# A change to a kernel

A Trainium2 kernel in Tile. Each change is traced through the code before it is run; then its result is given, and at the end why.

## The inputs

From the reference program:

~~~python
D_MODEL = 2048
BATCH = 1
SEQ = 512
DEPTH = 2
EXPAND = 2
D_INNER = EXPAND * D_MODEL
CONV_K = 4
EPS = 1e-6
LRU_WIDTH = D_INNER // 2
LRU_BLOCKS = 16
LRU_BLOCK = LRU_WIDTH // LRU_BLOCKS
LRU_C = 8.0
MLSTM_WIDTH = D_INNER - LRU_WIDTH
MLSTM_HEADS = 4
MLSTM_DV = MLSTM_WIDTH // MLSTM_HEADS
MLSTM_DQK = MLSTM_DV // 2
MLSTM_CHUNK = 64
MLSTM_GATE_IN = MLSTM_HEADS * (2 * MLSTM_DQK + MLSTM_DV)
EVEN_IN = LRU_WIDTH + MLSTM_WIDTH + D_INNER
SSD_HEADDIM = 64
SSD_HEADS = D_INNER // SSD_HEADDIM
SSD_GROUPS = 8
SSD_HPG = SSD_HEADS // SSD_GROUPS
SSD_STATE = 128
SSD_CHUNK = 128
SSD_CONV_DIM = D_INNER + 2 * SSD_GROUPS * SSD_STATE
SSD_IN = D_INNER + SSD_CONV_DIM + SSD_HEADS
N_EVEN = (DEPTH + 1) // 2
N_ODD = DEPTH // 2
kernel_name = "hybrid_rglru_mlstm_ssd_trunk"
~~~

The reference program's inputs, by name, type and shape:

~~~text
x: float32 [1, 512, 2048]
e_norm: float32 [1, 2048]
e_w_in: float32 [1, 2048, 8192]
e_conv_l_w: float32 [1, 4, 2048]
e_conv_l_b: float32 [1, 2048]
e_lru_wa: float32 [1, 16, 128, 128]
e_lru_ba: float32 [1, 2048]
e_lru_wx: float32 [1, 16, 128, 128]
e_lru_bx: float32 [1, 2048]
e_lru_lam: float32 [1, 2048]
e_conv_m_w: float32 [1, 4, 2048]
e_conv_m_b: float32 [1, 2048]
e_w_q: float32 [1, 4, 512, 256]
e_w_k: float32 [1, 4, 512, 256]
e_w_v: float32 [1, 4, 512, 512]
e_w_o: float32 [1, 4, 512, 512]
e_w_if: float32 [1, 4096, 8]
e_b_if: float32 [1, 8]
e_m_norm: float32 [1, 4, 512]
e_w_out: float32 [1, 4096, 2048]
o_norm: float32 [1, 2048]
o_w_in: float32 [1, 2048, 10304]
o_conv_w: float32 [1, 4, 6144]
o_conv_b: float32 [1, 6144]
o_dt_bias: float32 [1, 64]
o_a_log: float32 [1, 64]
o_d_skip: float32 [1, 64]
o_gnorm: float32 [1, 4096]
o_w_out: float32 [1, 4096, 2048]
final_norm: float32 [2048]
~~~

## The kernel

This version passes the check below.

~~~python
from contextlib import ExitStack
import numpy as np
import concourse.bass as bass
import concourse.tile as tile
from concourse import mybir
from concourse._compat import with_exitstack
F32 = mybir.dt.float32
F32R = mybir.dt.float32r
AF = mybir.ActivationFunctionType
ALU = mybir.AluOpType
PSUM = bass.MemoryType.PSUM
DRAM = bass.MemoryType.DRAM
P = 128
S = 512
D = 2048
KD = D // P
EPS = 1e-6
NH = 4
NG = 8
_W = [
    ("e_norm", 16),
    ("ident", 128), ("mask", 128), ("gsel", 36), ("o_norm", 16), ("f_norm", 16),
    ("cl_w", 64), ("cl_b", 16), ("ba", 16), ("bx", 16), ("lam", 16),
    ("cm_w", 64), ("cm_b", 16), ("m_norm", 16), ("b_i", 1), ("b_f", 1),
    ("oc_w", 192), ("oc_b", 48), ("dskip", 32), ("gnorm", 32),
    ("dt_b", 1), ("a_log", 1),
]
OFF = {}
_o = 0
for _n, _c in _W:
    OFF[_n] = (_o, _c)
    _o += _c
NPAR = _o
LAG = dict(P=6, rs=2, late=3, dtr=15, CB=5, xtr=4, st=3, yo=1, att_rs=3, vtr=2, aitr=12, num=4, pr=3)
QS = [(5, 10)] * (NG - 1) + [(3, 6)]
@with_exitstack
def trunk(ctx, tc, x_t, par, w_in0, w_qkvo, w_lru, w_if, w_out0, w_in1, w_out1, out):
    nc = tc.nc
    v, sc, gp, pe = nc.vector, nc.scalar, nc.gpsimd, nc.tensor
    MUL, ADD, SUB, MAX, MIN = ALU.mult, ALU.add, ALU.subtract, ALU.max, ALU.min
    cst = ctx.enter_context(tc.tile_pool(name="cst", bufs=1))
    wp = ctx.enter_context(tc.tile_pool(name="wp", bufs=3))
    pmm = ctx.enter_context(tc.tile_pool(name="pmm", bufs=3, space=PSUM))
    pax = ctx.enter_context(tc.tile_pool(name="pax", bufs=4, space=PSUM))
    pon = ctx.enter_context(tc.tile_pool(name="pon", bufs=1, space=PSUM))
    dr = ctx.enter_context(tc.tile_pool(name="dr", bufs=1, space=DRAM))
    def dma(o, i):
        return nc.sync.dma_start(o, i)
    prm = cst.tile([P, NPAR], F32, name="prm")
    def pc(name, j=0, n=1):
        o = OFF[name][0] + j
        return prm[:, o:o + n]
    ident = pc("ident", 0, 128)
    mask = pc("mask", 0, 128)
    eps = cst.tile([P, 1], F32, name="eps")
    v.memset(eps, EPS)
    ones_r = cst.tile([P, P], F32R, name="ones_r")
    ones = ones_r.bitcast(F32)
    r_bc = cst.tile([P, S], F32, name="r_bc")
    acc_t = cst.tile([P, KD, S], F32, name="acc")
    acc = [acc_t[:, k] for k in range(KD)]
    xh = [cst.tile([P, S], F32R, name=f"xh{k}") for k in range(KD)]
    xl = [cst.tile([P, S], F32R, name=f"xl{k}") for k in range(KD)]
    xpairs = list(zip(xh, xl))
    raws = [cst.tile([P, S + 3], F32, name=f"raw{i}") for i in range(2)]
    for t in raws:
        v.memset(t[:, 0:3], 0.0)
    raw_i = [0]
    def next_raw():
        raw_i[0] += 1
        return raws[raw_i[0] % len(raws)]
    gens = []
    def spawn(g):
        gens.append([0, g])
        step(gens[-1])
    def step(e):
        try:
            e[0] = next(e[1])
        except StopIteration:
            gens.remove(e)
    def tick():
        for e in list(gens):
            e[0] -= 1
            if e[0] <= 0:
                step(e)
    def drain():
        while gens:
            tick()
    def load_w(src, n=512, dst=None):
        with tc.high_priority(offset=3000):
            raw = wp.tile([P, 512], F32, tag="wraw", name="wraw")
            if dst is None:
                hi = wp.tile([P, 512], F32R, tag="whi", name="whi", bufs=4)
                lo = wp.tile([P, 512], F32R, tag="wlo", name="wlo", bufs=4)
            else:
                hi, lo = dst
            nc.sync.dma_start(raw[:, :n], src)
            sc.copy(hi[:, :n], raw[:, :n])
            v.tensor_tensor(lo[:, :n], raw[:, :n], hi[:, :n].bitcast(F32), op=SUB)
        return hi, lo
    def mm3(ps, w, mov, first, last):
        (wh, wl), (mh, ml) = w, mov
        pe.matmul(ps, wh, mh, start=first, stop=False)
        pe.matmul(ps, wh, ml, start=False, stop=False)
        pe.matmul(ps, wl, mh, start=False, stop=last)
    def proj(ps, chunks, mov):
        n = len(mov)
        i = 0
        for c, src in enumerate(chunks):
            hi, lo = load_w(src)
            for kk in range(4):
                ks = slice(kk * P, (kk + 1) * P)
                mm3(ps, (hi[:, ks], lo[:, ks]), mov[i], i == 0, i == n - 1)
                i += 1
            if c < len(chunks) - 1:
                tick()
    def split(hi, lo, src):
        sc.copy(hi, src)
        v.tensor_tensor(lo, src, hi.bitcast(F32), op=SUB)
    def mmt(name="mm"):
        return pmm.tile([P, S], F32, tag="mm", name=name)
    def axt(name="ax"):
        return pax.tile([P, S], F32, tag="ax", name=name)
    def recip(dst, src, w=S):
        for o in range(0, w, P):
            v.reciprocal(dst[:, o:o + P], src[:, o:o + P])
    def rstd(dst, ssq, n):
        hi, lo = st("rh", F32R), st("rl", F32R)
        split(hi, lo, ssq)
        yield LAG["rs"]
        ps = axt("rs")
        pe.matmul(ps, ones_r, hi, start=True, stop=False)
        pe.matmul(ps, ones_r, lo, start=False, stop=True)
        tmp = st("std")
        sc.activation(tmp, ps, AF.Sqrt, bias=eps, scale=1.0 / n)
        recip(dst, tmp)
    def log1p(dst, e, t1, t2):
        v.tensor_scalar(t1, e, 2.0, None, op0=ADD)
        v.reciprocal(t1, t1)
        v.tensor_tensor(t1, e, t1, op=MUL)
        v.tensor_tensor(t2, t1, t1, op=MUL)
        v.tensor_scalar(dst, t2, 1.0 / 15, 1.0 / 13, op0=MUL, op1=ADD)
        for c in (11, 9, 7, 5, 3, 1):
            v.tensor_tensor(dst, dst, t2, op=MUL)
            v.tensor_scalar(dst, dst, 1.0 / c, None, op0=ADD)
        v.scalar_tensor_tensor(dst, t1, 2.0, dst, op0=MUL, op1=MUL)
    def softplus(dst, x, s, t0, t1, t2):
        v.scalar_tensor_tensor(t0, x, -1.0, x, op0=MUL, op1=MAX)
        sc.activation(t0, t0, AF.Exp, scale=-1.0)
        log1p(dst, t0, t1, t2)
        v.tensor_scalar(t0, x, s, 0.0, op0=MUL, op1=MAX)
        v.tensor_tensor(dst, dst, t0, op=ADD)
    def evac(o, a, b, op):
        with tc.high_priority(offset=1000):
            v.tensor_tensor(o, a, b, op=op)
    def conv(dst, raw, w, b):
        sc.activation(dst, raw[:, 3:3 + S], AF.Identity, bias=b, scale=w[:, 3:4])
        for i in range(3):
            v.scalar_tensor_tensor(dst, raw[:, i:i + S], w[:, i:i + 1], dst, op0=MUL, op1=ADD)
    def prenorm(k, norm):
        sc.mul(xh[k], acc[k], pc(norm, k))
        v.scalar_tensor_tensor(xl[k], acc[k], pc(norm, k), xh[k].bitcast(F32), op0=MUL, op1=SUB)
    def sumsq(src, first, ssq, sq, eng=gp):
        if first:
            sc.activation(ssq, src, AF.Square)
        else:
            sc.activation(sq, src, AF.Square)
            eng.tensor_tensor(ssq, ssq, sq, op=ADD)
    def outproj(w_out, g, ys, js, done=None):
        for j in js:
            ps = mmt("po")
            proj(ps, [w_out[j, g]], ys)
            evac(acc[j], acc[j], ps, ADD)
            if done is not None:
                done(j)
            tick()
    def cols(w, j):
        return [w[j, c] for c in range(4)]
    qd = [dr.tile([2, P, S], F32, name=f"qd{h}") for h in range(NH)]
    kd = [dr.tile([2, P, S], F32, name=f"kd{h}") for h in range(NH)]
    vd = [dr.tile([P, 4, S], F32, name=f"vd{h}") for h in range(NH)]
    od = [dr.tile([4, P, S], F32, name=f"od{h}") for h in range(NH)]
    md = dr.tile([2 * NH, S], F32, name="md")
    pL0 = tc.tile_pool(name="L0", bufs=1)
    L0 = pL0.__enter__()
    sp = [L0, 7]
    def st(name="s", dt=F32):
        return sp[0].tile([P, S], dt, tag="s", name=name, bufs=sp[1])
    nlam = L0.tile([P, 16], F32, name="nlam")
    aiT = L0.tile([P, 16], F32, name="aiT")
    ln = [L0.tile([P, 16], F32, name=f"ln{i}") for i in range(3)]
    n0 = OFF["ident"][0]
    dma(prm[:, :n0], par[:, :n0])
    dma(acc_t[:, 0:1], x_t[:, 0:1])
    dma(acc_t[:, 1:2], x_t[:, 1:2])
    for k in range(2, KD, 2):
        dma(acc_t[:, k:k + 2], x_t[:, k:k + 2])
        if k == 4:
            dma(prm[:, n0:], par[:, n0:])
    for k in range(KD):
        prenorm(k, "e_norm")
    v.tensor_scalar(ones_r, mask, 0.0, 1.0, op0=MUL, op1=ADD)
    ssq0 = [st("ssq0"), st("ssq0b")]
    for k in range(KD):
        sumsq(acc[k], k < 2, ssq0[k % 2], None if k < 2 else st("sq"), gp if k % 2 else v)
    def yslot(name):
        return (L0.tile([P, S], F32R, tag="yh", name=name + "h", bufs=8),
                L0.tile([P, S], F32R, tag="yl", name=name + "l", bufs=8))
    pA = tc.tile_pool(name="A", bufs=1)
    PA = pA.__enter__()
    wif = PA.tile([P, 32, 8], F32, name="wif")
    dma(wif, w_if)
    ps_g = pon.tile([P, S], F32, tag="on", name="ps_g")
    v.memset(ps_g, 0.0)
    gcount = [0]
    def gate_mm(kt, rhs):
        for i in range(4):
            pe.matmul(ps_g[32 * i:32 * i + 8, :], wif[:, kt[i]], rhs[i],
                      start=(gcount[0] == 0), stop=(gcount[0] == 7), tile_position=(0, 32 * i))
        gcount[0] += 1
    for h in range(NH):
        xm, xc = [], []
        for t in range(4):
            j = 4 * h + t
            ps = mmt("xm")
            proj(ps, cols(w_in0, 16 + j), xpairs)
            if j == 0:
                v.tensor_tensor(ssq0[0], ssq0[0], ssq0[1], op=ADD)
                spawn(rstd(r_bc, ssq0[0], D))
                drain()
            raw = next_raw()
            evac(raw[:, 3:], ps, r_bc, MUL)
            m = yslot("xm")
            split(m[0], m[1], raw[:, 3:])
            xm.append(m)
            a = st("ca")
            conv(a, raw, pc("cm_w", 4 * j, 4), pc("cm_b", j))
            s = st("cs")
            sc.activation(s, a, AF.Sigmoid)
            v.tensor_tensor(a, a, s, op=MUL)
            c = yslot("xc")
            split(c[0], c[1], a)
            xc.append(c)
            tick()
            if j == 0:
                softplus(nlam, pc("lam", 0, 16), -1.0, *ln)
                v.tensor_scalar(nlam, nlam, -8.0, None, op0=MUL)
        zm = []
        for t in range(4):
            j = 4 * h + t
            ps = mmt("zm")
            proj(ps, cols(w_in0, 48 + j), xpairs)
            z = PA.tile([P, S], F32, tag="zm", name="zm", bufs=4)
            evac(z, ps, r_bc, MUL)
            s = st("zs")
            sc.activation(s, z, AF.Sigmoid)
            v.scalar_tensor_tensor(z, z, pc("m_norm", j), s, op0=MUL, op1=MUL)
            zm.append(z)
            tick()
        def vgen(vt, h, t):
            yield LAG["vtr"]
            pt = axt("vtr")
            for s in range(4):
                pe.transpose(pt[:, s * P:(s + 1) * P], vt[:, s * P:(s + 1) * P], ident)
            vn = PA.tile([P, 4, P], F32, tag="vn", name="vn", bufs=2)
            sc.copy(vn.rearrange("p a b -> p (a b)"), pt)
            dma(vd[h][:, :, t * P:(t + 1) * P], vn)
        def ggen(kt, rhs):
            yield 2
            gate_mm(kt, rhs)
        vts = []
        for t in range(4):
            ps = mmt("v")
            proj(ps, [w_qkvo[h, 4 + t]], xm)
            vt = PA.tile([P, S], F32, tag="vt", name="vt", bufs=5)
            sc.copy(vt, ps)
            vts.append(vt)
            spawn(vgen(vt, h, t))
            tick()
        spawn(ggen([16 + 4 * h + t for t in range(4)], vts))
        for t in range(4):
            ps = mmt("o")
            proj(ps, [w_qkvo[h, 8 + t]], xm)
            s = st("os")
            sc.activation(s, ps, AF.Sigmoid)
            v.tensor_tensor(zm[t], zm[t], s, op=MUL)
            dma(od[h][t], zm[t])
            tick()
        qk = []
        for t in range(4):
            ps = mmt("qk")
            proj(ps, [w_qkvo[h, t]], xc)
            q = PA.tile([P, S], F32, tag="qk", name="qk", bufs=4)
            if t < 2:
                sc.copy(q, ps)
                dma(qd[h][t], q)
            else:
                sc.activation(q, ps, AF.Copy, scale=1.0 / 16)
                dma(kd[h][t - 2], q)
            qk.append(q)
            tick()
        spawn(ggen([2 * h, 2 * h + 1, 8 + 2 * h, 9 + 2 * h], qk))
    def gates():
        g_s = st("gs")
        sc.copy(g_s, ps_g)
        yield 1
        pg = axt("pg")
        pe.matmul(pg[0:36], pc("gsel", 0, 36), g_s, start=True, stop=True)
        g_i, g_f, g_t0, g_t1, g_t2 = [st(f"g{i}")[0:4] for i in range(5)]
        g_G = st("gG")[0:4]
        v.tensor_scalar(g_i, pg[0:4], pc("b_i")[0:4], None, op0=ADD)
        sc.copy(g_f, pg[32:36])
        v.tensor_scalar(g_f, g_f, pc("b_f")[0:4], None, op0=ADD)
        softplus(g_G, g_f, -1.0, g_t0, g_t1, g_t2)
        for c in range(4):
            cs = slice(c * P, (c + 1) * P)
            v.tensor_tensor_scan(g_t0[:, cs], ones[0:4], g_G[:, cs],
                                 0.0 if c == 0 else g_t0[:, c * P - 1:c * P], op0=MUL, op1=ADD)
        v.tensor_tensor(g_i, g_i, g_t0, op=ADD)
        v.tensor_tensor_scan(g_t1, g_i, g_i, 0.0, op0=MAX, op1=MAX)
        v.tensor_tensor(g_t2, g_t0, g_t1, op=SUB)
        sc.activation(g_t2, g_t2, AF.Exp)
        dma(md[0:NH], g_t1)
        dma(md[NH:2 * NH], g_t2)
        yield LAG["aitr"]
        pt = axt("aitr")
        for s in range(4):
            pe.transpose(pt[:, 4 * s:4 * s + 4], g_i[:, s * P:(s + 1) * P], ident[0:4, 0:4])
        sc.copy(aiT, pt[:, 0:16])
    def lru_tile(j, out_y):
        ps = mmt("xl")
        proj(ps, cols(w_in0, j), xpairs)
        raw = next_raw()
        evac(raw[:, 3:], ps, r_bc, MUL)
        xc = PB.tile([P, S], F32, tag="xc", name="xc", bufs=2)
        conv(xc, raw, pc("cl_w", 4 * j, 4), pc("cl_b", j))
        ch = PB.tile([P, S], F32R, tag="ch", name="ch", bufs=1)
        cl = PB.tile([P, S], F32R, tag="cl", name="cl", bufs=1)
        split(ch, cl, xc)
        tick()
        psz = mmt("zl")
        proj(psz, cols(w_in0, 32 + j), xpairs)
        z = PB.tile([P, S], F32, tag="z", name="z", bufs=1)
        evac(z, psz, r_bc, MUL)
        spawn(lru_gates(j, xc, ch, cl, z, out_y))
        tick()
    def lru_gates(j, xc, ch, cl, z, out_y):
        yield LAG["pr"]
        wh, wl = load_w(w_lru[j], 256)
        pr, pi = axt("pr"), axt("pi")
        for b, pg in ((0, pr), (1, pi)):
            ws = slice(b * P, (b + 1) * P)
            mm3(pg, (wh[:, ws], wl[:, ws]), (ch, cl), True, True)
        r = st("r")
        i = st("i")
        s = st("zs")
        sc.activation(r, pr, AF.Sigmoid, bias=pc("ba", j))
        sc.activation(i, pi, AF.Sigmoid, bias=pc("bx", j))
        sc.activation(s, z, AF.Sigmoid)
        v.tensor_tensor(z, z, s, op=MUL)
        v.tensor_tensor(i, i, xc, op=MUL)
        v.tensor_scalar(r, r, nlam[:, j:j + 1], None, op0=MUL)
        a = st("a")
        sc.activation(a, r, AF.Exp)
        sc.activation(r, r, AF.Tanh, scale=-1.0)
        a2 = st("a2")
        sc.activation(a2, a, AF.Square)
        v.scalar_tensor_tensor(r, a2, 1.0, r, op0=ADD, op1=MUL)
        sc.activation(r, r, AF.Sqrt)
        v.tensor_tensor(i, i, r, op=MUL)
        v.tensor_tensor_scan(r, a, i, 0.0, op0=MUL, op1=ADD)
        v.tensor_tensor(r, r, z, op=MUL)
        y = yslot("yl")
        split(y[0], y[1], r)
        out_y.append(y)
    def attention(h, out_y):
        def at(name):
            return PB.tile([P, S], F32, tag="at", name=name, bufs=6)
        q = [at("q") for _ in range(2)]
        k = [at("k") for _ in range(2)]
        for t in range(2):
            dma(q[t], qd[h][t])
            dma(k[t], kd[h][t])
        M, em = at("M"), at("em")
        dma(M, md[h].partition_broadcast(P))
        dma(em, md[NH + h].partition_broadcast(P))
        yield LAG["P"]
        pt = []
        for j in range(4):
            n = S - j * P
            p = PB.tile([P, n], F32, tag=f"P{j}", name="Pt", bufs=1)
            v.tensor_scalar(p, M[:, j * P:], aiT[:, 4 * j + h:4 * j + h + 1], 0.0, op0=SUB, op1=MAX)
            sc.activation(p, p, AF.Exp, scale=-1.0)
            gp.tensor_tensor(p[:, :P], p[:, :P], mask, op=MUL)
            pt.append(p)
        yield 1
        for j in range(4):
            n = S - j * P
            ps = axt("S")
            for t in range(2):
                pe.matmul(ps[:, :n], k[t][:, j * P:(j + 1) * P], q[t][:, j * P:],
                          start=(t == 0), stop=(t == 1))
            v.tensor_tensor(pt[j], pt[j], ps[:, :n], op=MUL)
            if j == 1:
                yield 1
        psum = st("psum")
        sc.copy(psum, pt[0])
        for j in range(1, 4):
            gp.tensor_tensor(psum[:, j * P:], psum[:, j * P:], pt[j], op=ADD)
        yield LAG["num"]
        hs = []
        for t in range(4):
            pn = axt("num")
            V = PB.tile([P, 4, P], F32, tag="V", name="V", bufs=2)
            dma(V, vd[h][:, :, t * P:(t + 1) * P])
            for j in range(4):
                pe.matmul(pn[:, j * P:], V[:, j], pt[j], start=(j == 0), stop=(j == 3))
            if t == 0:
                pd = axt("den")
                pe.matmul(pd, ones, psum, start=True, stop=True)
                ad = st("ad")
                sc.activation(ad, pd, AF.Abs)
                v.tensor_tensor(em, em, ad, op=MAX)
                recip(em, em)
                ssq = st("ssq")
            hh = at("h")
            v.tensor_tensor(hh, pn, em, op=MUL)
            hs.append(hh)
            sumsq(hh, t == 0, ssq, None if t == 0 else st("sq"))
            yield 1
        yield LAG["att_rs"]
        yield from rstd(ssq, ssq, S)
        for t in range(4):
            og = PB.tile([P, S], F32, tag="og", name="og", bufs=1)
            dma(og, od[h][t])
            v.tensor_tensor(og, og, ssq, op=MUL)
            v.tensor_tensor(hs[t], hs[t], og, op=MUL)
            y = yslot("ym")
            split(y[0], y[1], hs[t])
            out_y.append(y)
    drain()
    pA.__exit__(None, None, None)
    pB = tc.tile_pool(name="B", bufs=1)
    PB = pB.__enter__()
    spawn(gates())
    for g in range(4):
        yl, ym = [], []
        for t in range(4):
            lru_tile(4 * g + t, yl)
            if t == 0:
                spawn(attention(g, ym))
        while len(ym) < 4:
            tick()
        ssq1 = st("ssq1") if g == 3 else None
        def last(j):
            prenorm(j, "o_norm")
            sumsq(acc[j], j == 0, ssq1, None if j == 0 else st("sq"))
        outproj(w_out0, 4 + g, ym, range(KD))
        assert len(yl) == 4
        outproj(w_out0, g, yl, range(KD), done=last if g == 3 else None)
    dad = dr.tile([64, S], F32, name="dad")
    ed = dr.tile([64, S], F32, name="ed")
    dcd = dr.tile([64, 2], F32, name="dcd")
    ps = mmt("dt")
    proj(ps, cols(w_in1, 80), xpairs)
    spawn(rstd(r_bc, ssq1, D))
    drain()
    pB.__exit__(None, None, None)
    pL0.__exit__(None, None, None)
    L1 = ctx.enter_context(tc.tile_pool(name="L1", bufs=1))
    sp[0], sp[1] = L1, 6
    def lt(tag, bufs=1, shape=(P, S), dt=F32):
        return L1.tile(list(shape), dt, tag=tag, name=tag, bufs=bufs)
    dasT, dtT, dwT = [lt(n, shape=(P, 4, 64)) for n in ("dasT", "dtT", "dwT")]
    dcb = lt("dcb", shape=(P, 64, 2))
    na = lt("na", shape=(P, 1))[0:64]
    dc = lt("dc", shape=(P, 2))[0:64]
    def dtgen():
        d0 = st("d0")[0:64]
        dt = st("dt")[0:64]
        t0, t1, t2 = st("t0")[0:64], st("t1")[0:64], st("t2")[0:64]
        v.tensor_tensor(d0, ps[0:64], r_bc[0:64], op=MUL)
        v.tensor_scalar(d0, d0, pc("dt_b")[0:64], None, op0=ADD)
        softplus(dt, d0, 1.0, t0, t1, t2)
        sc.activation(na, pc("a_log")[0:64], AF.Exp)
        v.tensor_scalar(na, na, -1.0, None, op0=MUL)
        v.tensor_scalar(t0, dt, na, None, op0=MUL)
        for c in range(4):
            cs = slice(c * P, (c + 1) * P)
            v.tensor_tensor_scan(d0[:, cs], ones[0:64], t0[:, cs], 0.0, op0=MUL, op1=ADD)
            sc.activation(t1[:, cs], d0[:, cs], AF.Exp, scale=-1.0, bias=d0[:, (c + 1) * P - 1:(c + 1) * P])
        dma(dad, d0)
        sc.activation(t2, d0, AF.Exp)
        dma(ed, t2)
        v.tensor_copy(dc, t2.rearrange("p (c l) -> p c l", l=P)[:, 1:3, P - 1])
        dma(dcd, dc)
        dma(dcb.rearrange("p a b -> p (a b)"), dcd.rearrange("a b -> (a b)").partition_broadcast(P))
        v.tensor_tensor(t1, t1, dt, op=MUL)
        yield LAG["dtr"]
        for src, dst in ((d0, dasT), (dt, dtT), (t1, dwT)):
            pt = axt("dtr")
            for c in range(4):
                pe.transpose(pt[:, c * 64:(c + 1) * 64], src[:, c * P:(c + 1) * P], ident[0:64, 0:64])
            sc.copy(dst.rearrange("p a b -> p (a b)"), pt[:, 0:256])
    def yslot1(name):
        return lt("yh", 6, dt=F32R), lt("yl", 6, dt=F32R)
    def xbc(j, dst):
        ps = mmt("xbc")
        proj(ps, cols(w_in1, 32 + j), xpairs)
        raw = next_raw()
        evac(raw[:, 3:], ps, r_bc, MUL)
        conv(dst, raw, pc("oc_w", 4 * j, 4), pc("oc_b", j))
        s = st("xs")
        sc.activation(s, dst, AF.Sigmoid)
        v.tensor_tensor(dst, dst, s, op=MUL)
    def bcgen(G):
        Bt, Ct = G["Bt"], G["Ct"]
        CB, Bn = lt("CB", shape=(P, 4, P)), lt("Bn", shape=(P, 3 * P))
        G["CB"], G["Bn"] = CB, Bn
        yield LAG["CB"]
        ps = axt("CB")
        for c in range(4):
            cs = slice(c * P, (c + 1) * P)
            pe.matmul(ps[:, cs], Bt[:, cs], Ct[:, cs], start=True, stop=True)
        v.tensor_tensor(CB, ps.rearrange("p (c l) -> p c l", l=P),
                        mask.unsqueeze(1).to_broadcast([P, 4, P]), op=MUL)
        ps = axt("Btr")
        for c in range(3):
            cs = slice(c * P, (c + 1) * P)
            pe.transpose(ps[:, cs], Bt[:, cs], ident)
        sc.copy(Bn, ps[:, :3 * P])
    def pair(G, t, xs):
        Ct, CB, Bn = G["Ct"], G["CB"], G["Bn"]
        j = 4 * G["g"] + t
        h0 = 2 * j
        pts = []
        dabs = []
        for e in range(2):
            dab = lt("dab", 2)
            dma(dab, dad[h0 + e].partition_broadcast(P))
            dabs.append(dab)
        E = lt("E", 1)
        dma(E[0:64], ed[h0].partition_broadcast(64))
        dma(E[64:128], ed[h0 + 1].partition_broadcast(64))
        yield LAG["xtr"]
        ps = axt("xtr")
        for c in range(4):
            cs = slice(c * P, (c + 1) * P)
            pe.transpose(ps[:, cs], xs[:, cs], ident)
        p4 = ps.rearrange("p (c h d) -> p c h d", h=2, d=64)
        xdt = lt("xdt", 2, (P, 4, P))
        xw = lt("xw", 2, (P, 3, P))
        v.tensor_tensor(xw.rearrange("p c (h d) -> p c h d", d=64), p4[:, 0:3],
                        dwT[:, 0:3, h0:h0 + 2].unsqueeze(3).to_broadcast([P, 3, 2, 64]), op=MUL)
        v.tensor_tensor(xdt.rearrange("p c (h d) -> p c h d", d=64), p4,
                        dtT[:, :, h0:h0 + 2].unsqueeze(3).to_broadcast([P, 4, 2, 64]), op=MUL)
        for e in range(2):
            pt = lt("Pt", 2, (P, 4, P))
            for c in range(4):
                v.tensor_scalar(pt[:, c], dabs[e][:, c * P:(c + 1) * P], dasT[:, c, h0 + e:h0 + e + 1], 0.0,
                                op0=SUB, op1=MIN)
            sc.activation(pt, pt, AF.Exp)
            v.tensor_tensor(pt, pt, CB, op=MUL)
            pts.append(pt)
        yield LAG["st"]
        pst = axt("st")
        for c in range(3):
            cs = slice(c * P, (c + 1) * P)
            pe.matmul(pst[:, cs], Bn[:, cs], xw[:, c], start=True, stop=True)
        Sx = lt("Sx", 1, (P, 3, P))
        sc.copy(Sx[:, 0], pst[:, 0:P])
        for c in (1, 2):
            v.tensor_tensor(Sx[:, c].rearrange("p (h d) -> p h d", d=64),
                            Sx[:, c - 1].rearrange("p (h d) -> p h d", d=64),
                            dcb[:, h0:h0 + 2, c - 1].unsqueeze(2).to_broadcast([P, 2, 64]), op=MUL)
            v.tensor_tensor(Sx[:, c], Sx[:, c], pst[:, c * P:(c + 1) * P], op=ADD)
        pd = axt("yd")
        for c in range(4):
            for e in range(2):
                pe.matmul(pd[e * 64:(e + 1) * 64, c * P:(c + 1) * P], xdt[:, c, e * 64:(e + 1) * 64],
                          pts[e][:, c], start=True, stop=True)
        v.scalar_tensor_tensor(xs, xs, pc("dskip", j), pd, op0=MUL, op1=ADD)
        yield LAG["yo"]
        po = axt("yo")
        for c in range(1, 4):
            cs = slice(c * P, (c + 1) * P)
            pe.matmul(po[:, cs], Sx[:, c - 1], Ct[:, cs], start=True, stop=True)
        v.tensor_tensor(E[:, P:], E[:, P:], po[:, P:], op=MUL)
        v.tensor_tensor(xs[:, P:], xs[:, P:], E[:, P:], op=ADD)
        G["y"][t] = xs
    def ztile(G, t):
        j = 4 * G["g"] + t
        ps = mmt("z")
        proj(ps, cols(w_in1, j), xpairs)
        z = lt("z", 1)
        evac(z, ps, r_bc, MUL)
        s = st("zs")
        sc.activation(s, z, AF.Sigmoid)
        v.tensor_tensor(z, z, s, op=MUL)
        def fin():
            while G["y"][t] is None:
                yield 1
            y = G["y"][t]
            v.tensor_tensor(y, y, z, op=MUL)
            if t == 0:
                G["ssq"] = lt("ssq")
            sumsq(y, t == 0, G["ssq"], None if t == 0 else st("sq"))
            G["n"] += 1
        spawn(fin())
    def late(G):
        while G["n"] < 4:
            yield 1
        yield LAG["late"] if G["g"] < NG - 1 else 1
        ssq = G["ssq"]
        yield from rstd(ssq, ssq, S)
        for t in range(4):
            y = G["y"][t]
            v.scalar_tensor_tensor(y, y, pc("gnorm", 4 * G["g"] + t), ssq, op0=MUL, op1=MUL)
            if G["g"] == NG - 1 and t >= 2:
                p = xpairs[KD - 4 + t]
            else:
                p = yslot1("y")
            split(p[0], p[1], y)
            G["out"].append(p)
    spawn(dtgen())
    prev = None
    for g in range(NG):
        G = dict(g=g, y=[None] * 4, n=0, out=[])
        G["Bt"], G["Ct"] = lt("Bt"), lt("Ct")
        xbc(32 + g, G["Bt"])
        tick()
        xbc(40 + g, G["Ct"])
        spawn(bcgen(G))
        tick()
        def q(lo, hi):
            if prev is not None and hi > lo:
                assert len(prev["out"]) == 4
                outproj(w_out1, prev["g"], prev["out"], range(lo, hi))
        for t in range(4):
            xs = lt("xs", 5)
            xbc(4 * g + t, xs)
            spawn(pair(G, t, xs))
            tick()
            if t == 1:
                q(0, QS[g][0])
        for t in range(4):
            ztile(G, t)
            tick()
            if t == 1:
                q(*QS[g])
        spawn(late(G))
        q(QS[g][1], KD)
        prev = G
    drain()
    wl = [load_w(w_out1[j, NG - 1], dst=xpairs[j] if j < KD - 2 else None) for j in range(KD)]
    H = S // 2
    for hf in range(2):
        hs = slice(hf * H, (hf + 1) * H)
        ssq = st("ssq2")[:, :H]
        for j in range(KD):
            pst = mmt("po")
            for kk in range(4):
                ks = slice(kk * P, (kk + 1) * P)
                y = prev["out"][kk]
                mm3(pst[:, :H], (wl[j][0][:, ks], wl[j][1][:, ks]), (y[0][:, hs], y[1][:, hs]), kk == 0, kk == 3)
            a = acc[j][:, hs]
            evac(a, a, pst[:, :H], ADD)
            sumsq(a, j == 0, ssq, None if j == 0 else st("sq")[:, :H])
            sc.mul(a, a, pc("f_norm", j))
        r = r_bc[:, hs]
        ps = axt("rs")
        pe.matmul(ps[:, :H], ones, ssq, start=True, stop=True)
        std = st("std")[:, :H]
        sc.activation(std, ps[:, :H], AF.Sqrt, bias=eps, scale=1.0 / D)
        recip(r, std, H)
        for j in range(KD):
            a = acc[j][:, hs]
            (gp if j in (2, 3, 6, 7, 11) else v).tensor_tensor(a, a, r, op=MUL)
            if j % 4 == 3:
                dma(out[hf, :, j - 3:j + 1], acc_t[:, j - 3:j + 1, hs])
def _cm(vec):
    return np.ascontiguousarray(vec.reshape(-1, P).T)
def _wpack(w, nch):
    k, n = w.shape
    return np.ascontiguousarray(
        w.reshape(nch, 4, P, n // P, P).transpose(3, 0, 2, 1, 4)).reshape(n // P, nch, P, 4 * P)
def _taps(w):
    t, c = w.shape
    return np.ascontiguousarray(w.reshape(t, c // P, P).transpose(2, 1, 0)).reshape(P, -1)
def _col(vec, at=0):
    o = np.zeros((P, 1), np.float32)
    o[at:at + vec.shape[0], 0] = vec
    return o
def _pack(i):
    i = {k: np.asarray(a) for k, a in i.items()}
    gsel = np.zeros((P, 36), np.float32)
    for b in range(4):
        for c in range(2 * NH):
            gsel[32 * b + c, c if c < NH else 32 + c - NH] = 1.0
    par = {
        "ident": np.eye(P, dtype=np.float32),
        "mask": np.triu(np.ones((P, P), np.float32)),
        "gsel": gsel,
        "e_norm": _cm(i["e_norm"][0]), "o_norm": _cm(i["o_norm"][0]), "f_norm": _cm(i["final_norm"]),
        "cl_w": _taps(i["e_conv_l_w"][0]), "cl_b": _cm(i["e_conv_l_b"][0]),
        "ba": _cm(i["e_lru_ba"][0]), "bx": _cm(i["e_lru_bx"][0]), "lam": _cm(i["e_lru_lam"][0]),
        "cm_w": _taps(i["e_conv_m_w"][0]), "cm_b": _cm(i["e_conv_m_b"][0]),
        "m_norm": _cm(i["e_m_norm"][0].reshape(-1)),
        "b_i": _col(i["e_b_if"][0, :NH]), "b_f": _col(i["e_b_if"][0, NH:]),
        "oc_w": _taps(i["o_conv_w"][0]), "oc_b": _cm(i["o_conv_b"][0]),
        "dskip": _cm(np.repeat(i["o_d_skip"][0], 64)), "gnorm": _cm(i["o_gnorm"][0]),
        "dt_b": _col(i["o_dt_bias"][0]), "a_log": _col(i["o_a_log"][0]),
    }
    par = np.concatenate([par[n] for n, _ in _W], axis=1)
    w_if = i["e_w_if"][0].reshape(32, P, 2 * NH).transpose(1, 0, 2)
    qkvo = np.stack([
        np.concatenate([_wpack(i[n][0, h], 1)[:, 0] for n in ("e_w_q", "e_w_k", "e_w_v", "e_w_o")])
        for h in range(NH)])
    w1 = i["o_w_in"][0]
    w1 = np.concatenate([w1, np.zeros((D, 64), np.float32)], axis=1)
    return {
        "x_t": np.ascontiguousarray(i["x"][0].T.reshape(KD, P, S).transpose(1, 0, 2)),
        "par": np.ascontiguousarray(par),
        "w_in0": _wpack(i["e_w_in"][0], 4),
        "w_qkvo": np.ascontiguousarray(qkvo),
        "w_lru": np.concatenate([i["e_lru_wa"][0], i["e_lru_wx"][0]], axis=2),
        "w_if": np.ascontiguousarray(w_if),
        "w_out0": _wpack(i["e_w_out"][0], 8),
        "w_in1": _wpack(w1, 4),
        "w_out1": _wpack(i["o_w_out"][0], 8),
    }
def kernel(**inputs):
    import concourse.bacc as bacc
    from concourse.bass_utils import run_bass_kernel_spmd
    packed = _pack(inputs)
    nc = bacc.Bacc("TRN2", target_bir_lowering=False, num_devices=1)
    arrays, args = {}, []
    for name, a in packed.items():
        arrays[f"in_{name}_dram"] = a
        args.append(nc.dram_tensor(f"in_{name}_dram", a.shape, F32, kind="ExternalInput").ap())
    args.append(nc.dram_tensor("out_0_dram", (2, P, KD, S // 2), F32, kind="ExternalOutput").ap())
    with tile.TileContext(nc) as tc:
        trunk(tc, *args)
    r = run_bass_kernel_spmd(nc, [arrays], core_ids=[0])
    o = r.results[0]["out_0_dram"]
    return np.ascontiguousarray(o.transpose(0, 3, 2, 1)).reshape(1, S, D)
~~~

## The check

Each version is built for the chip and then run in the instruction-level simulator with its race detector on. The run must end, and the outputs must be finite and agree with the reference within bounds. A version can fail by a data race, a semaphore race, a deadlock, NaN or inf, wrong values, a read of memory that it has not written, or a refusal by the build. The simulator fills memory that was never written with NaN and refuses most reads of bytes that still belong to an earlier tile. Tile gives a tile its slot at its first write; tiles of one tag take their slots in the order in which the code first writes them, while other ready work may be reordered; a deadlock over slots is found when the kernel is built.

## Change 1, to the kernel above

~~~diff
--- before.py
+++ after.py
@@ -31,7 +31,7 @@
     OFF[_n] = (_o, _c)
     _o += _c
 NPAR = _o
-LAG = dict(P=6, rs=2, late=3, dtr=15, CB=5, xtr=4, st=3, yo=1, att_rs=3, vtr=2, aitr=12, num=4, pr=3)
+LAG = dict(P=2, rs=2, late=3, dtr=15, CB=5, xtr=4, st=3, yo=1, att_rs=3, vtr=2, aitr=12, num=5, pr=3)
 QS = [(5, 10)] * (NG - 1) + [(3, 6)]
 @with_exitstack
 def trunk(ctx, tc, x_t, par, w_in0, w_qkvo, w_lru, w_if, w_out0, w_in1, w_out1, out):
@@ -300,6 +300,7 @@
             qk.append(q)
             tick()
         spawn(ggen([2 * h, 2 * h + 1, 8 + 2 * h, 9 + 2 * h], qk))
+    ready = []
     def gates():
         g_s = st("gs")
         sc.copy(g_s, ps_g)
@@ -322,11 +323,13 @@
         sc.activation(g_t2, g_t2, AF.Exp)
         dma(md[0:NH], g_t1)
         dma(md[NH:2 * NH], g_t2)
+        ready.append(True)
         yield LAG["aitr"]
         pt = axt("aitr")
         for s in range(4):
             pe.transpose(pt[:, 4 * s:4 * s + 4], g_i[:, s * P:(s + 1) * P], ident[0:4, 0:4])
         sc.copy(aiT, pt[:, 0:16])
+        ready.append(True)
     def lru_tile(j, out_y):
         ps = mmt("xl")
         proj(ps, cols(w_in0, j), xpairs)
@@ -381,10 +384,14 @@
         for t in range(2):
             dma(q[t], qd[h][t])
             dma(k[t], kd[h][t])
+        while not ready:
+            yield 1
         M, em = at("M"), at("em")
         dma(M, md[h].partition_broadcast(P))
         dma(em, md[NH + h].partition_broadcast(P))
         yield LAG["P"]
+        while len(ready) < 2:
+            yield 1
         pt = []
         for j in range(4):
             n = S - j * P
@@ -443,21 +450,26 @@
     pB = tc.tile_pool(name="B", bufs=1)
     PB = pB.__enter__()
     spawn(gates())
+    pend = None
     for g in range(4):
         yl, ym = [], []
+        spawn(attention(g, ym))
         for t in range(4):
             lru_tile(4 * g + t, yl)
-            if t == 0:
-                spawn(attention(g, ym))
-        while len(ym) < 4:
-            tick()
-        ssq1 = st("ssq1") if g == 3 else None
-        def last(j):
-            prenorm(j, "o_norm")
-            sumsq(acc[j], j == 0, ssq1, None if j == 0 else st("sq"))
-        outproj(w_out0, 4 + g, ym, range(KD))
-        assert len(yl) == 4
-        outproj(w_out0, g, yl, range(KD), done=last if g == 3 else None)
+            if t == 0 and pend is not None:
+                assert len(pend[0]) == 4 and len(pend[1]) == 4
+                outproj(w_out0, g - 1, pend[0], range(KD))
+                outproj(w_out0, 3 + g, pend[1], range(KD))
+        pend = (yl, ym)
+    while len(ym) < 4:
+        tick()
+    outproj(w_out0, 7, ym, range(KD))
+    assert len(yl) == 4
+    ssq1 = st("ssq1")
+    def last(j):
+        prenorm(j, "o_norm")
+        sumsq(acc[j], j == 0, ssq1, None if j == 0 else st("sq"))
+    outproj(w_out0, 3, yl, range(KD), done=last)
     dad = dr.tile([64, S], F32, name="dad")
     ed = dr.tile([64, S], F32, name="ed")
     dcd = dr.tile([64, 2], F32, name="dcd")
@@ -502,6 +514,7 @@
             for c in range(4):
                 pe.transpose(pt[:, c * 64:(c + 1) * 64], src[:, c * P:(c + 1) * P], ident[0:64, 0:64])
             sc.copy(dst.rearrange("p a b -> p (a b)"), pt[:, 0:256])
+        ready.append(True)
     def yslot1(name):
         return lt("yh", 6, dt=F32R), lt("yl", 6, dt=F32R)
     def xbc(j, dst):
@@ -529,6 +542,7 @@
             cs = slice(c * P, (c + 1) * P)
             pe.transpose(ps[:, cs], Bt[:, cs], ident)
         sc.copy(Bn, ps[:, :3 * P])
+        G["bc"] = True
     def pair(G, t, xs):
         Ct, CB, Bn = G["Ct"], G["CB"], G["Bn"]
         j = 4 * G["g"] + t
@@ -543,6 +557,7 @@
         dma(E[0:64], ed[h0].partition_broadcast(64))
         dma(E[64:128], ed[h0 + 1].partition_broadcast(64))
         yield LAG["xtr"]
+        assert G["bc"] and len(ready) == 3
         ps = axt("xtr")
         for c in range(4):
             cs = slice(c * P, (c + 1) * P)
@@ -625,7 +640,7 @@
     spawn(dtgen())
     prev = None
     for g in range(NG):
-        G = dict(g=g, y=[None] * 4, n=0, out=[])
+        G = dict(g=g, bc=False, y=[None] * 4, n=0, out=[])
         G["Bt"], G["Ct"] = lt("Bt"), lt("Ct")
         xbc(32 + g, G["Bt"])
         tick()
~~~

### Trace

1. Hunks in order.
 - `LAG`: P goes from 6 to 2, num from 4 to 5.
 - `ready = []` is new. `gates()` appends to it after the `md` stores and again after the `aiT` copy.
 - `attention` polls `ready` before loading M/em (tag `at`, 6 slots) and before reading `aiT`.
 - Group loop: `attention(g)` is spawned before the four `lru_tile` calls. The two `outproj` calls of group g-1 move after tile 0 of group g, with a tail for group 3. This touches tags `yh`/`yl` (8 slots), `s` (7), `at`, `ax`, `mm`, `whi`/`wlo`.
 - `dtgen` appends once more to `ready`. `bcgen` sets `G["bc"]`. `pair` asserts both. `G` gains `bc=False`.

2. Tick arithmetic. `proj` over `cols` has 4 chunks and ticks 3 times. `lru_tile` has two such projections plus two ticks, so 8. An `outproj` chunk list has length 1, so it ticks only through its own `tick()`: 16 per call, 32 for a pair.

3. Group 0: is `md` written before M is read, and `aiT` before `pt`? `spawn(gates())` runs to `yield 1`. Attention issues the q/k loads, sees `ready` empty and yields 1. At tick 1 `gates` is first in `gens`: it stores `md`, appends, and yields 12. Attention then loads M and em and yields 2. From tick 3 it polls. At tick 13 `gates` writes `aiT` and appends, and attention, later in the same pass, reads it. Program order has writer before reader both times, and Tile tracks those dependencies. Closed by `while not ready` for `md` and `while len(ready) < 2` for `aiT`.

4. Rest of attention 0: S at ticks 14 and 15, then 5, num at 20 to 23, 24 yields 3, rstd at 27, y written at 29. Group 0 ends at tick 32, so `ym` has 4 and every `at` tile has its last access issued before attention 1 asks for `at` slots. Live `at` count: four q/k plus M, em is 6. Later em plus four h is 5, with q/k finished at S. It fits.

5. Do the `pend` asserts hold? Tile 3's `lru_gates` is spawned after tick 31 with lag 3, so it runs at tick 34. The assert is reached at tick 40. Group 1's attention needs 18 ticks from its spawn (2+1+1+5+1+1+1+1+3+2), so it finishes at tick 50, inside the 32 outproj ticks and well before group 2. Group 2 spawns at 96 and group 3 at 160, with the same margins. Each `pend` holds 4 and 4. In the tail, group 3's `ym` is complete near tick 178. Its last `yl` arrives two ticks into `outproj(w_out0, 7, ...)`, before `assert len(yl) == 4`. Closed.

6. Do the y slots deadlock? First writes in order: yl0, yl1, yl2, four ym, yl3 fill 8. Then `lru_gates(4)`, spawned after tick 39, runs at tick 42, after j=0 and j=1 of `outproj(w_out0, 0, ...)`, and its `split` wants a ninth `yh`. Its slot frees only after matmuls at j=15, later in the code. At tick 50 attention 1 wants four more. So these writes wait on later code; does that later code wait on them?

7. The later outproj needs `wraw`/`whi`/`wlo`, `mm`, old y tiles and `acc`. The only shared tag with the blocked generators is the weight set: `lru_gates(4)` takes one at tick 42 and frees it after the pr/pi matmuls. Those need `ax` slots, whose earlier holders are num/den tiles. They drain through `hh`, `ad` and `em`, none of which needs a y slot. While yl4 is blocked only its `r` stays pinned in tag `s`; with `ssq`, that leaves 5 of 7 for attention's sq, rh, rl and std. `outproj` without `done` uses no `s` tile. Blocked ym splits pin `hs` in `at`, and the next `at` request comes at tick 96.

8. Could the blocked ACT copy stall the queue ahead of the weight copies? A write without a slot is not ready, and ready work may be reordered past it; the weight copies are also raised by `tc.high_priority(offset=3000)` and `evac` by 1000. After `outproj` on `pend[0]` four slots free, and after `pend[1]` four more. Whether slots rotate or come from a free pool, the chain ends in old y tiles already written. No cycle.

9. Tag `s` in group 0: `gates` uses seven tiles, but only `g_i` survives to tick 13. `lru_gates(0)` at tick 10 needs five, total six. At tick 18 psum plus five is six, and at 26 ssq plus five is six. It fits.

10. `ch`, `cl`, `z` have one slot. `lru_gates(j)` runs on the second inner tick of the next tile's first `proj`, before that tile writes `ch`; at t=0 of groups 1 to 3 it runs inside outproj. Reads precede the next tile's write in code.

11. Indices: group g uses `g - 1` for yl and `3 + g` for ym, covering 0..2 and 4..6; the tail uses 7 and 3. Each output block is added once. `last` runs only on the final call, so `acc[j]` is complete at `prenorm`, and all `w_in0` readers of `xh` are earlier. `ssq1` is first written at j=0.

12. The `pair` assert: `dtgen` has lag 15 and finishes at tick 15 of that phase. B and C cost 8 ticks; the first xbc reaches 11, and the pair is spawned with 4, waking at tick 15. `dtgen` is earlier in `gens`, so `ready` is 3 in that pass. `bcgen`, spawned after tick 7 with 5, finishes at 12. In later groups bc is again set before the pair wakes.

13. No new instruction, operand form or pool size appears, so placement and legality do not change. The order of adding yl before ym for `pend` alters only rounding. The riskiest new point is the ninth y tile at tick 42; it is closed because outproj depends only on weights, `mm`, `acc` and old y tiles. A pass is expected, with a slot deadlock as the remaining doubt.

Verdict before the run: it passes the check (chance of passing: 86 in 100).

### Result

The version passed the check.

## Why change 1 passed

A near version produced NaN or inf:

~~~text
NonfiniteError: md_130 has 65536 nan elements, 100%
~~~

From that version to this one (the hunks that bear on the fault; 5 others are left out):

~~~diff
--- before.py
+++ after.py
@@ -324,4 +324,5 @@
         dma(md[0:NH], g_t1)
         dma(md[NH:2 * NH], g_t2)
+        ready.append(True)
         yield LAG["aitr"]
         pt = axt("aitr")
@@ -384,9 +385,11 @@
             dma(q[t], qd[h][t])
             dma(k[t], kd[h][t])
+        while not ready:
+            yield 1
         M, em = at("M"), at("em")
         dma(M, md[h].partition_broadcast(P))
         dma(em, md[NH + h].partition_broadcast(P))
         yield LAG["P"]
-        while not ready:
+        while len(ready) < 2:
             yield 1
         pt = []
@@ -448,19 +451,24 @@
     PB = pB.__enter__()
     spawn(gates())
+    pend = None
     for g in range(4):
         yl, ym = [], []
-        for t in range(4):
-            if t == 0:
-                spawn(attention(g, ym))
+        spawn(attention(g, ym))
+        for t in range(4):
             lru_tile(4 * g + t, yl)
-        while len(ym) < 4:
-            tick()
-        ssq1 = st("ssq1") if g == 3 else None
-        def last(j):
-            prenorm(j, "o_norm")
-            sumsq(acc[j], j == 0, ssq1, None if j == 0 else st("sq"))
-        outproj(w_out0, 4 + g, ym, range(KD))
-        assert len(yl) == 4
-        outproj(w_out0, g, yl, range(KD), done=last if g == 3 else None)
+            if t == 0 and pend is not None:
+                assert len(pend[0]) == 4 and len(pend[1]) == 4
+                outproj(w_out0, g - 1, pend[0], range(KD))
+                outproj(w_out0, 3 + g, pend[1], range(KD))
+        pend = (yl, ym)
+    while len(ym) < 4:
+        tick()
+    outproj(w_out0, 7, ym, range(KD))
+    assert len(yl) == 4
+    ssq1 = st("ssq1")
+    def last(j):
+        prenorm(j, "o_norm")
+        sumsq(acc[j], j == 0, ssq1, None if j == 0 else st("sq"))
+    outproj(w_out0, 3, yl, range(KD), done=last)
     dad = dr.tile([64, S], F32, name="dad")
     ed = dr.tile([64, S], F32, name="ed")
~~~

The place most easily broken is the load of M and em from `md`. `spawn(attention(g, ym))` now comes straight after `spawn(gates())`, and `gates` stops at its `yield 1` before `dma(md[0:NH], g_t1)`. Tile orders a read after a write only if the write is traced first, so the order in which these generators step decides the case.

In this version attention 0 polls `while not ready`. Tick 1 steps `gates` first: it traces both `md` stores and runs the first `ready.append(True)`. Attention then traces the two loads in the same pass. `while len(ready) < 2` does the same for `aiT` at tick 13.

The near version also spawned attention at t == 0 before `lru_tile`, but its only poll stood after `yield LAG["P"]`, so both loads were traced before any store. Its message names `md_130`, with 65536 NaN elements: 128 × 512, one row broadcast over P partitions, likely the M load (em has the same size). The check states that unwritten memory holds NaN.

In the passing kernel the spawn stood after `lru_tile(4 * g + t, yl)`, whose 8 ticks let `gates` store `md` first.

On a chip. No chip run of this version is shown, and a pass in the simulator leaves that open.

The trace in hindsight. Step 3 decided it: "tick 1 `gates` is first in `gens`: it stores `md`, appends", and attention loads afterwards. Its ticks 1, 3 and 13 recount correctly.

The chain 13, 14, 15, 20 to 23, 24, 27, 29, the 18 ticks of group 1, the spawns at 96 and 160, the ninth y tile at tick 42 and the meeting at tick 15 all recount.

Step 13 ranked the y slots as the riskiest point, while the near run shows `md` was the place that broke. Step 8 hedges over the allocator with "Whether slots rotate or come from a free pool"; the pass settles that the build finds no slot cycle. It also settles the asserts in steps 5 and 12.

To carry over. When a change spawns a reader generator earlier, step the generators by hand and check that the DRAM store is traced before the load. A flag guards only the reads placed after its poll, and only the writes placed before its append.
